# A change to a kernel

A Trainium2 kernel in Tile. Each change is traced through the code before it is run; then its result is given, and at the end why.

## The inputs

From the reference program:

~~~python
D_MODEL = 1024
BATCH = 1
SEQ = 256
DEPTH = 2
N_A_LAYERS = DEPTH // 2
N_B_LAYERS = DEPTH - N_A_LAYERS
EPS = 1e-6
NEG_INF = -1e30
ROPE_THETA = 10000.0
GLA_HEADS = 4
GLA_DK = D_MODEL // (2 * GLA_HEADS)
GLA_DV = D_MODEL // GLA_HEADS
GLA_GATE_RANK = 16
GLA_TAU = 16.0
GLA_CHUNK = 64
GLA_IN = 2 * GLA_HEADS * GLA_DK + 2 * GLA_HEADS * GLA_DV + GLA_GATE_RANK
NSA_HEADS = 16
NSA_KV_HEADS = 4
NSA_GROUP = NSA_HEADS // NSA_KV_HEADS
NSA_HEAD_DIM = D_MODEL // NSA_HEADS
CMP_BLOCK = 32
CMP_STRIDE = 16
CMP_HIDDEN = 4 * NSA_HEAD_DIM
SEL_BLOCK = 64
SEL_TOPK = 16
WINDOW = 512
NSA_QCHUNK = 32
NSA_IN = NSA_HEADS * NSA_HEAD_DIM + 3 * NSA_HEADS
NSA_KV_OUT = 6 * NSA_KV_HEADS * NSA_HEAD_DIM
FORCE_SCORE = 1e4
FFN_DIM = 2816
CONV_WIDTH = 3
gather_blocks = jax.vmap(jax.vmap(lambda blocks, ix: blocks[ix]))
DEPTH_2 = 1
CHUNK = 64
N_META = 16
D_MIX = D_MODEL
M_HEADS = 4
M_HEAD_DIM = (D_MIX // 2) // M_HEADS
M_WIDTH = M_HEADS * M_HEAD_DIM
CONV_W = 4
F_HEADS = 8
def setup_inputs(seed=0):
    out = dict(first_inputs(seed))
    for name, value in second_inputs(seed + 1).items():
        if name != "x":
            out[name + "_2"] = value
    return out
def setup_inputs(seed=0):
    import zlib
    import numpy as np
    out = dict(_drawn_inputs(seed))
    spreads = {}
    factors = {'gla_norm': 3.693,
     'kv_norm': 8.0,
     'cmp_pe_k': 8.0,
     'cmp_pe_v': 6.925,
     'norm_mix_2': 4.118,
     'b_igate_2': 64.0,
     'm_out_norm_2': 21.805,
     'f_q_norm_2': 8.0,
     'f_k_norm_2': 8.0,
     'norm_ffn_2': 22.996}
    for name, (base, spread) in spreads.items():
        noise = np.random.default_rng([zlib.crc32(name.encode()), seed]).standard_normal(out[name].shape)
        drawn = base * np.exp(spread * noise) if base else spread * noise
        out[name] = __import__('jax').numpy.asarray(drawn.astype(out[name].dtype))
    for name, factor in factors.items():
        out[name] = (out[name] * factor).astype(out[name].dtype)
    return out
~~~

## The kernel

This version passes the check below. Parts that the changes do not touch are left out, as marked.

~~~python
from contextlib import ExitStack
import concourse.bass as bass
import concourse.tile as tile
from concourse import mybir
F32 = mybir.dt.float32
F32R = mybir.dt.float32r
BF = mybir.dt.bfloat16
I32 = mybir.dt.int32
U32 = mybir.dt.uint32
AF = mybir.ActivationFunctionType
ALU = mybir.AluOpType
AX = mybir.AxisListType.X
PSUM = bass.MemoryType.PSUM
D = 1024
KT = 8
T = 256
NMETA = 16
L2 = T + NMETA
FF = 2816
NF = FF // 128
EPS = 1e-6
NEG = -1e30
class Pack:
    def __init__(self):
        self.parts, self.at, self.n = [], {}, 0
    def add(self, name, a):
        import numpy as np
        a = np.asarray(a, dtype=np.float32).reshape(128, -1)
        self.at[name] = (self.n, self.n + a.shape[1])
        self.n += a.shape[1]
        self.parts.append(a)
    def array(self):
        import numpy as np
        return np.ascontiguousarray(np.concatenate(self.parts, axis=1))
GAINS = ("mix0", "gla", "ffn0", "kv", "mix1", "ffn1", "fin", "mix2", "ffn2")
GLA_LEVELS = (64, 32, 16, 8, 4, 2, 1)
MASKED = (16, 8, 4, 2, 1)
def prep(inp):
# ... lines 39 to 41 left out
    def cols(v):
        return v.reshape(-1, 128).T
    def wunits(w):
        k, f = w.shape
        return np.ascontiguousarray(w.reshape(k // 128, 128, f // 128, 128).transpose(2, 1, 0, 3)).reshape(f // 128, 128, k)
    def tunits(w):
        k, f = w.shape
        return np.ascontiguousarray(w.reshape(k // 256, 2, 128, f // 512, 512).transpose(3, 0, 2, 1, 4)).reshape(f // 512 * (k // 256), 128, 1024)
    A = {}
# ... lines 51 to 64 left out
    PG = Pack()
# ... lines 66 to 83 left out
    PN = Pack()
# ... lines 85 to 87 left out
    PN.add("cos", np.tile(np.cos(ang), (4, 1)))
    PN.add("sin", np.tile(np.sin(ang), (4, 1)))
# ... lines 90 to 119 left out
    PM = Pack()
# ... lines 121 to 142 left out
class Net:
    RAW, SPL = 4, 4
    TT = ((0, 128), (128, 128))
    TM = ((0, NMETA), (NMETA, 128), (NMETA + 128, 128))
    def __init__(self, tc, A, at, stack):
# ... lines 148 to 156 left out
        self.pp = stack.enter_context(tc.tile_pool(name="ps", bufs=8, space=PSUM))
# ... lines 158 to 163 left out
    def pool(self, name, stack=None, side=None):
        return (stack or self.es).enter_context(self.tc.tile_pool(name=name, bufs=1, side=side, reuse_waits="tile"))
    def t(self, pool, shape, dt=F32, tag=None, bufs=None):
        self.k += 1
        kw = {}
        if tag:
            kw["tag"] = tag
        if bufs:
            kw["bufs"] = bufs
        return pool.tile(shape, dt, name=f"{tag or 'v'}_{self.k}", **kw)
    def ps(self):
        self.k += 1
        return self.pp.tile([128, 512], F32, name=f"ps_{self.k}", tag="ps")
    def consts(self, name, pool):
        n = self.A[name].shape[1]
        t = self.t(pool, [128, n])
        self.nc.scalar.dma_start(t, self.A[name])
        self.ctiles[name] = t
    def cc(self, what, src="c0"):
        a, b = self.at[src][what]
        return self.ctiles[src][:, a:b]
    def tick(self, n=1):
        for _ in range(n):
            while self.bg:
                try:
                    next(self.bg[0])
                    break
                except StopIteration:
                    self.bg.pop(0)
    def drain(self):
        while self.bg:
            self.tick()
    def unit(self, ap):
        nc = self.nc
        raw = self.t(self.wp, [128, 1024], F32, tag="raw", bufs=self.RAW)
        nc.sync.dma_start(raw, ap)
        hi = self.t(self.wp, [128, 1024], F32R, tag="whi", bufs=self.SPL)
        nc.scalar.activation(hi, raw, AF.Copy)
        lo = self.t(self.wp, [128, 1024], F32R, tag="wlo", bufs=self.SPL)
        nc.vector.tensor_sub(lo, raw, hi.bitcast(F32))
        return hi, lo
    def split(self, hi, lo, src):
        self.nc.scalar.activation(hi, src, AF.Copy)
        self.nc.vector.tensor_sub(lo, src, hi.bitcast(F32))
    def mm3(self, o, lh, ll, rh, rl, first, last):
        nc = self.nc
        nc.tensor.matmul(o, lh, rh, start=first, stop=False)
        nc.tensor.matmul(o, lh, rl, start=False, stop=False)
        nc.tensor.matmul(o, ll, rh, start=False, stop=last)
    def unit_w(self, ap, xh, xl, n, o):
        hi, lo = self.unit(ap)
        for k in range(KT):
            s = slice(k * 128, (k + 1) * 128)
            self.mm3(o, hi[:, s], lo[:, s], xh[:, k, :n], xl[:, k, :n], k == 0, k == KT - 1)
    def gemm_w(self, units, xh, xl, n, evac, per=1, ticks=1):
        p = None
        for i in range(units.shape[0]):
            if i % per == 0:
                p = self.ps()
            self.unit_w(units[i], xh, xl, n, p[:, (i % per) * n:(i % per) * n + n])
            self.tick(ticks)
            if i % per == per - 1:
                evac(i // per, p)
# ... lines 227 to 239 left out
    def root(self, pool, v, n, scale):
        r = self.t(pool, [128, n])
        self.nc.gpsimd.tensor_scalar(r, v, scale, EPS, op0=ALU.mult, op1=ALU.add)
        self.nc.gpsimd.tensor_tensor(r, r, self.neg[:, :n], op=ALU.pow)
        return r
# ... lines 245 to 258 left out
    def open_right(self, gains, extra=()):
        self.right = ExitStack()
        self.rp = self.pool(f"right{self.k}", self.right, "right")
        self.gains = {}
        for g in gains:
            t = self.gains[g] = self.t(self.rp, [128, D])
            i = GAINS.index(g)
            self.nc.scalar.dma_start(t, self.A["gains"][i:i + 1].to_broadcast([128, D]))
    def close_right(self):
        self.right.close()
    def xt(self, pool=None, n=T, tag="xt"):
        return [self.t(pool or self.ap, [128, KT, n], F32R, tag=tag + c, bufs=1) for c in "hl"]
    def turn_half(self, xn, hi, lo, k, at):
        p = self.ps()
        for j in range(4):
            self.nc.tensor.transpose(p[:, j * 128:(j + 1) * 128], xn[:, j * 128:(j + 1) * 128], self.ident)
        src = p.rearrange("p (k t) -> p k t", k=4)
        self.split(hi[:, k:k + 4, at:at + 128], lo[:, k:k + 4, at:at + 128], src)
    class Norm:
        def __init__(self, net, x, dests, at=0):
            self.n, self.x, self.dests, self.at = net, x, dests, at
            self.src = x
            self.ss = net.t(net.rp, [128, 4])
            self.xn = {}
        def half(self, t, g):
            return self.x[:, t, g * 512:(g + 1) * 512]
        def square(self, ss, t, g, x):
            sq = self.n.t(self.n.rp, [128, 512], BF, tag="sq", bufs=1)
            self.n.nc.vector.scalar_tensor_tensor(sq, x, 1.0 / D, x, op0=ALU.mult, op1=ALU.mult, accum_out=ss[:, 2 * t + g:2 * t + g + 1])
        def stat(self, t, g):
            self.square(self.ss, t, g, self.half(t, g))
        def pow(self, v):
            r = self.n.t(self.n.rp, [128, 1], tag="nr", bufs=4)
            self.n.nc.gpsimd.tensor_tensor(r, v, self.n.neg[:, 0:1], op=ALU.pow)
            return r
        def root(self, t):
            v = self.n.t(self.n.rp, [128, 1], tag="nv", bufs=4)
            self.n.nc.gpsimd.tensor_scalar(v, self.ss[:, 2 * t:2 * t + 1], self.ss[:, 2 * t + 1:2 * t + 2], EPS, op0=ALU.add, op1=ALU.add)
            return self.pow(v)
        def scale(self, t, i):
            for g in range(2):
                c = slice(g * 512, (g + 1) * 512)
                xn = self.xn[t, g, i] = self.n.t(self.n.rp, [128, 512], tag="xn", bufs=3)
                self.n.nc.vector.scalar_tensor_tensor(xn, self.src[:, t, c], self.rs[t], self.n.gains[self.dests[i][0]][:, c],
                                                      op0=ALU.mult, op1=ALU.mult)
        rs = {}
        def start(self, t):
            self.rs = {**self.rs, t: self.root(t)}
            self.scale(t, 0)
        def turn(self, t, g, i=0):
            _, hi, lo = self.dests[i]
            self.n.turn_half(self.xn[t, g, i], hi, lo, 4 * g, self.at + t * 128)
        def second(self):
            for t in range(2):
                self.scale(t, 1)
                yield
                for g in range(2):
                    self.turn(t, g, 1)
                    yield
    class Norm2(Norm):
        def __init__(self, net, x, dests, at):
            super().__init__(net, x, dests, at)
            self.s2 = net.t(net.rp, [128, 4])
            self.src = net.t(net.rp, [128, 2, D])
        def square(self, ss, t, g, x):
            sq = self.n.t(self.n.rp, [128, 512], BF, tag="sq", bufs=1)
            self.n.nc.scalar.activation(sq, x, AF.Square, scale=1.0 / 32.0, accum_out=ss[:, 2 * t + g:2 * t + g + 1])
        def stat(self, t, g):
            c = slice(g * 512, (g + 1) * 512)
            self.n.nc.vector.tensor_mul(self.src[:, t, c], self.half(t, g), self.n.gains["fin"][:, c])
            self.square(self.ss, t, g, self.half(t, g))
            self.square(self.s2, t, g, self.src[:, t, c])
        def root(self, t):
            nc = self.n.nc
            r = self.r = super().root(t)
            v = self.n.t(self.n.rp, [128, 1], tag="nv", bufs=4)
            nc.gpsimd.tensor_scalar(v, self.s2[:, 2 * t:2 * t + 1], self.s2[:, 2 * t + 1:2 * t + 2], r, op0=ALU.add, op1=ALU.mult)
            nc.gpsimd.tensor_scalar(v, v, r, EPS, op0=ALU.mult, op1=ALU.add)
            r2 = self.pow(v)
            nc.gpsimd.tensor_mul(r2, r2, r)
            return r2
        def start(self, t):
            super().start(t)
            self.n.nc.scalar.activation(self.x[:, t], self.src[:, t], AF.Copy, scale=self.r)
    def add_half(self, nrm, t, g, p):
        h = nrm.half(t, g)
        self.nc.vector.tensor_add(h, p, h)
        nrm.stat(t, g)
    class Residual:
        def __init__(self, net, units, xh, xl):
            self.n, self.units, self.xh, self.xl = net, units, xh, xl
            self.ps = None
            self.done = 0
        def prod(self, ps, t, u, un):
            hi, lo = un
            for j in range(2):
                k, s = 2 * u + j, slice(512 * j, 512 * j + 512)
                a = slice(t * 128, t * 128 + 128)
                self.n.mm3(ps[t], self.xh[:, k, a], self.xl[:, k, a], hi[:, s], lo[:, s], k == 0, k == KT - 1)
        def step(self):
            if not self.ps:
                self.ps = [self.n.ps() for _ in range(2)]
            un = self.n.unit(self.units[self.done])
            for t in range(2):
                self.prod(self.ps, t, self.done, un)
            self.done += 1
        def finish(self, nrm, fill=None):
            n = self.n
            while self.done < 4:
                self.step()
                n.tick()
            for t in range(2):
# ... lines 371 to 391 left out
        def prod(i):
            a = slice(tt[i][0], tt[i][0] + 128)
            for u in range(4):
                for j in range(2):
                    k, s = 2 * u + j, slice(512 * j, 512 * j + 512)
                    self.mm3(ps[i], xh[:, k, a], xl[:, k, a], un[u][0][:, s], un[u][1][:, s], k == 0, k == KT - 1)
        for i in range(len(tt) - 1):
            prod(i)
        def rest():
            prod(len(tt) - 1)
            return ps
# ... lines 403 to 419 left out
    def gla(self):
        nc = self.nc
        with ExitStack() as es:
# ... lines 423 to 439 left out
            E = {}
# ... lines 441 to 443 left out
            def view(a, m):
                return a.rearrange("p (n u m) -> p n u m", u=2, m=m)
# ... lines 446 to 465 left out
            def decay(m):
                n = 512 // m
                e = E[m] = self.t(sp, [128, 1024])
                ev, bv = view(e, m), view(bf, m)
                r = bv[:, :, 0, m - 1:m].to_broadcast([128, n, m])
                nc.vector.tensor_sub(ev[:, :, 0], r, bv[:, :, 0])
                nc.vector.tensor_sub(ev[:, :, 1], bv[:, :, 1], r)
                nc.scalar.activation(e, e, AF.Exp, scale=1.0 / 16.0)
            def evac_a(i, p):
                if i == 0:
                    nc.vector.tensor_copy(aT, p[:16, :T])
                    self.bg.append(decays())
                    return
                w, h = divmod(i - 1, 4)
                if w == 0:
                    nc.scalar.activation(qk[:, 0, h], p[:, :T], AF.Copy)
                else:
                    nc.scalar.activation(qk[:, 1, h], p[:, :T], AF.Copy, scale=128.0 ** -0.5)
# ... lines 484 to 562 left out
            def evac_b(g, ps):
                for t in range(2):
                    s = slice((g % 2) * 512, (g % 2) * 512 + 512)
                    if g < 2:
                        nc.scalar.activation(v[:, t, s], ps[t], AF.Copy)
                    else:
                        nc.scalar.activation(rg[:, t, s], ps[t], AF.Silu)
# ... lines 570 to 577 left out
    def ffn(self, l, after, lead):
        nc = self.nc
        with ExitStack() as es:
# ... lines 581 to 603 left out
            def prod(f, t, g):
                hi, lo = un[f]
                s, w = slice(t * 128, t * 128 + 128), slice(512 * g, 512 * g + 512)
                self.mm3(ps[t][g], gh[:, f, s], gl[:, f, s], hi[:, w], lo[:, w], f == 0, f == NF - 1)
            un = {}
            LAST = 4
# ... lines 610 to 641 left out
    def load_w1(self, i):
        if i < 8:
            n, i = "kv"[i // 4], i % 4
            w = self.w1[n, i] = self.t(self.rp, [128, 4, 256])
            self.nc.sync.dma_start(w, self.A[f"cw1{n}"][:, 4 * i:4 * i + 4])
    def before_nsa(self):
        self.open_right(["kv", "mix1"])
        self.consts("cn", self.kp)
        self.kh, self.kl = self.xt(self.rp, tag="kt")
        self.w1 = {}
        return lambda: self.Norm(self, self.x, [("kv", self.kh, self.kl), ("mix1", self.xh, self.xl)])
    def nsa(self):
        nc = self.nc
        cn = lambda n: self.cc(n, "cn")
        with ExitStack() as es:
# ... lines 657 to 672 left out
            gt = self.t(sp, [128, 2, 48])
            pcT = self.t(sp, [128, 2, T])
            mm = lambda o, l, rr, first=False, last=False: nc.tensor.matmul(o, l, rr, start=first, stop=last, skip_group_check=True)
            def rope(dst, raw):
                p = self.ps()
                nc.tensor.matmul(p, cn("rot"), raw.rearrange("p j t -> p (j t)"), start=True, stop=True)
                u = self.t(sp, [128, 2, T], tag="rp", bufs=1)
                nc.vector.tensor_mul(u, p.rearrange("p (j t) -> p j t", j=2), cn("sin")[:, None, :].to_broadcast([128, 2, T]))
                nc.gpsimd.tensor_mul(dst, raw, cn("cos")[:, None, :].to_broadcast([128, 2, T]))
                nc.vector.tensor_add(dst, dst, u)
            def rope_later(*a):
                yield
                rope(*a)
                yield
            xs = {}
            def spread(n, raw):
                yield
                xx = xs[n] = [self.t(sp, [128, 520]) for i in range(2)]
                nc.gpsimd.memset(xx[1][:, 512:], 0.0)
                for e in range(2):
                    p = self.ps()
                    nc.tensor.matmul(p, cn(f"dup{e}"), raw.rearrange("p j t -> p (j t)"), start=True, stop=True)
                    src = p.rearrange("p (j b s u) -> p j b s u", j=2, b=16, u=2)
                    for par in range(2):
                        r = slice(64 * par, 64 * par + 64)
                        for i in range(2):
                            nc.vector.tensor_add(xx[i][:, :512].rearrange("p (j e b s) -> p j e b s", j=2, e=2, s=8)[r, :, e],
                                                 src[r, :, :, :, par],
                                                 cn(f"pe{n}")[r, 8 * i:8 * i + 8][:, None, None, :].to_broadcast([64, 2, 16, 8]))
                yield
            def compress(n):
                xx = xs[n]
                ph = self.ps()
                for jj in range(16):
                    src = xx[jj // 8].rearrange("p (n s) -> p n s", s=8)[:, jj // 8:jj // 8 + 64, jj % 8]
                    for u in range(2):
                        mm(ph[:, u * 64:(u + 1) * 64], w1[n, jj // 4][:, jj % 4, u * 128:(u + 1) * 128], src, jj == u == 0, jj == 15)
                    if jj % 4 == 3:
                        yield
                gT = self.t(sp, [128, 2, 64], tag="geT", bufs=1)
                nc.scalar.activation(gT.rearrange("p u n -> p (u n)"), ph[:, :128], AF.Gelu_apprx_tanh)
                yield
                p = self.ps()
                if n == "k":
                    for u in range(2):
                        nc.tensor.matmul(p[:, :64], cn("w2k")[:, u * 128:(u + 1) * 128], gT[:, u], start=u == 0, stop=u == 1)
                    for par in range(2):
                        r = slice(64 * par, 64 * par + 64)
                        nc.vector.tensor_copy(kc[r, :, par, :15], p[r, :64].rearrange("p (j u n) -> p j u n", j=2, u=2)[:, :, par, :15])
                    yield
                    return
                for h in range(4):
                    for u in range(2):
                        nc.tensor.matmul(p[:15, h * 64:(h + 1) * 64], gT[:, u, h * 16:h * 16 + 15], cn("w2v")[:, u * 64:(u + 1) * 64],
                                         start=u == 0, stop=u == 1)
                nc.vector.tensor_copy(vc[:15], p[:15, :256])
                yield
                p = self.ps()
                nc.tensor.matmul(p[:, :256], cn("rep")[:16], vc, start=True, stop=True)
                for j in range(2):
                    nc.vector.tensor_mul(vblk[:, 4 * j:4 * j + 4],
                                         p[:, j * 128:(j + 1) * 128].rearrange("p (u d) -> p u d", u=2)[:, None].to_broadcast([128, 4, 2, 64]),
                                         cn("blk").rearrange("p (g u) -> p g u", u=2)[:, :, :, None].to_broadcast([128, 4, 2, 64]))
                yield
            def evac_kv(i, p):
                raw = self.t(sp, [128, 2, T], tag="kraw", bufs=2)
                nc.scalar.activation(raw.rearrange("p j t -> p (j t)"), p, AF.Copy)
                self.bg.insert(0, spread("kv"[i], raw) if i < 2 else rope_later(kT[:, i - 2], raw))
                if i < 2:
                    self.bg.append(compress("kv"[i]))
            ps = self.rest()
            for t in range(2):
                nc.scalar.activation(vs[:, t], ps[t], AF.Copy)
            sec = self.nrm.second()
            self.bg.append(sec)
            self.gemm_w(self.A["kv_a"], kh, kl, T, evac_kv, per=2, ticks=2)
            for _ in sec:
                pass
            p = self.ps()
            self.unit_w(self.A["nsa_q"][0], xh, xl, T, p[:, :T])
            def gates(p):
                e = self.t(sp, [48, T])
                nc.scalar.activation(e, p[:48, :T], AF.Exp, scale=-1.0)
                yield
                p = self.ps()
                for t in range(2):
                    nc.tensor.transpose(p[:, t * 48:(t + 1) * 48], e[:, t * 128:(t + 1) * 128], self.ident[:48, :48])
                gf = gt.rearrange("p t c -> p (t c)")
                nc.vector.tensor_scalar(gf, p[:, :96], 1.0, None, op0=ALU.add)
                nc.vector.reciprocal(gf, gf)
                yield
            self.bg.append(gates(p))
            def comp(j):
                pc = [self.ps() for _ in range(2)]
                ct = self.t(sp, [128, T], tag="ct", bufs=1)
                for i in range(2):
                    for g in range(2):
                        f = 2 * i + g
                        nc.tensor.matmul(pc[i][32 * f:32 * f + 32, :T], kc[:, j].rearrange("p u n -> p (u n)"), qT[:, 4 * j + f],
                                         start=True, stop=True, tile_position=(0, 32 * f))
                    a = slice(64 * i, 64 * i + 64)
                    nc.scalar.activation(ct[a], pc[i][a, :T], AF.Copy)
                yield
                p = self.ps()
                for t in range(2):
                    nc.tensor.transpose(p[:, t * 128:(t + 1) * 128], ct[:, t * 128:(t + 1) * 128], self.ident)
                sc = self.t(sp, [128, 2, 8, 16], tag="csc", bufs=1)
                full = [128, 2, 8, 16]
                m = self.t(sp, [128, 16], tag="cm", bufs=1)
                flat = sc.rearrange("p t h n -> p (t h) n")
                mk = lambda n: cn(n).rearrange("p (t n) -> p t n", t=2)[:, :, None].to_broadcast(full)
                mb = m[:, :, None].to_broadcast([128, 16, 16])
                nc.vector.tensor_add(sc, p[:, :256].rearrange("p (t h n) -> p t h n", t=2, h=8), mk("cmask"))
                nc.vector.tensor_reduce(m, flat, axis=AX, op=ALU.max)
                nc.vector.tensor_sub(flat, flat, mb)
                nc.scalar.activation(sc, sc, AF.Exp)
                yield
                nc.vector.tensor_mul(sc, sc, mk("cones"))
                nc.vector.tensor_reduce(m, flat, axis=AX, op=ALU.add)
                nc.vector.tensor_scalar(m, m, 1e-30, None, op0=ALU.max)
                nc.vector.reciprocal(m, m)
                m3 = m.rearrange("p (t h) -> p t h", t=2)
                nc.vector.tensor_mul(m3, m3, gt[:, :, 8 * j:8 * j + 8])
                nc.vector.tensor_mul(flat, flat, mb)
                yield
                p = self.ps()
                for t in range(2):
                    nc.tensor.transpose(p[:, t * 128:(t + 1) * 128], sc[:, t].rearrange("p h n -> p (h n)"), self.ident)
                nc.scalar.activation(pcT[:, j], p[:, :T], AF.Copy)
                yield
            S, SC, PT, PO, P0 = {}, {}, {}, {}, {}
            def scores(h):
                f, par = divmod(h, 2)
                j = f // 4
                r = slice(64 * par, 64 * par + 64)
                b1, b0 = self.ps(), self.ps()
                for br in range(2):
                    mm(b1[:, br * 256:(br + 1) * 256], qr[r, f, 128:], kT[r, br, j], br == 0)
                mm(b1.rearrange("p (u k) -> p u k", u=2)[:, :, 128:], bid, bcm[:, None, :].to_broadcast([128, 2, 128]), last=True)
                for br in range(2):
                    mm(b0[:, br * 128:(br + 1) * 128], qr[r, f, :128], kT[r, br, j, :128], br == 0)
                mm(b0[:, :256], bid, bcm[:, None, :].to_broadcast([128, 2, 128]), last=True)
                m = self.t(s2, [128, 2, 2], tag="sm", bufs=3)
                if par == 0:
                    SC[f] = self.t(s2, [128, 2, 2, 2], tag="ssum", bufs=3)
                s = SC[f]
                pr = {}
                for t, b, n in ((1, b1, 256), (0, b0, 128)):
                    bv = b[:, :2 * n].rearrange("p (u k) -> p u k", u=2)
                    nc.vector.tensor_reduce(m[:, t], bv, axis=AX, op=ALU.max)
                    nc.vector.tensor_scalar(m[:, t], m[:, t], -1.0, None, op0=ALU.mult)
                    q = pr[t] = self.t(s2, [128, 2, n], tag=f"p{t}", bufs=3)
                    for br in range(2):
                        nc.scalar.activation(q[:, br], bv[:, br], AF.Exp, bias=m[:, t, br:br + 1], accum_out=s[:, t, br, par:par + 1])
                S[h] = pr
                if par:
                    nc.vector.reciprocal(s, s)
                    nc.vector.tensor_mul(s, s, gt[:, :, 16:48].rearrange("p t (b f h) -> p t b f h", b=2, h=2)[:, :, :, f])
            def turned(h):
                f, par = divmod(h, 2)
                pr = S.pop(h)
                p1 = self.ps()
                for c in range(2):
                    for br in range(2):
                        nc.tensor.transpose(p1[:, (2 * c + br) * 128:(2 * c + br + 1) * 128], pr[1][:, br, c * 128:(c + 1) * 128], self.ident)
                if par == 0:
                    P0[f] = self.ps()
                p0 = P0[f]
                for br in range(2):
                    nc.tensor.transpose(p0[:, (2 * par + br) * 128:(2 * par + br + 1) * 128], pr[0][:, br], self.ident)
                t1 = PT[h] = self.t(s2, [128, 2, 2, 128], tag="pt1", bufs=3)
                nc.scalar.activation(t1.rearrange("p c u k -> p (c u k)"), p1, AF.Copy)
                if par:
                    t0 = PT[f, 0] = self.t(s2, [128, 2, 2, 128], tag="pt0", bufs=2)
                    nc.vector.tensor_copy(t0.rearrange("p h u k -> p (h u k)"), p0)
            def values(f):
                j = f // 4
                po = self.ps().rearrange("p (t u h d) -> p t u h d", t=2, u=2, h=2)
                t0 = PT.pop((f, 0))
                for par in range(2):
                    t1 = PT.pop(2 * f + par)
                    hk = 2 * j + par
                    for br in range(2):
                        c = slice(br * 256 + hk * 64, br * 256 + hk * 64 + 64)
                        mm(po[:, 1, br, par], t1[:, 0, br], vs[:, 0, c], par == br == 0)
                        mm(po[:, 1, br, par], t1[:, 1, br], vs[:, 1, c])
                        mm(po[:, 0, br, par], t0[:, par, br], vs[:, 0, c], last=True)
                u = self.t(s2, [128, 2, 2, 2, 64], tag="ou", bufs=2)
                fl = lambda a: a.rearrange("p t u h d -> p (t u h) d")
                nc.vector.tensor_mul(fl(u), fl(po), SC.pop(f).rearrange("p t u h -> p (t u h)")[:, :, None].to_broadcast([128, 8, 64]))
                o = PO[f] = self.t(s2, [128, 2, 128], tag="os", bufs=2)
                nc.gpsimd.tensor_add(o.rearrange("p t (h d) -> p t h d", h=2), u[:, :, 0], u[:, :, 1])
            def outs(f):
                o = PO.pop(f)
                p = self.ps()[:, :T]
                mm(p, vblk[:, f].rearrange("p u d -> p (u d)"), pcT[:, f // 4], True)
                for t in range(2):
                    mm(p[:, t * 128:(t + 1) * 128], o[:, t], self.ident, last=True)
                self.split(oh[:, f], ol[:, f], p)
            def heads():
                LA = 1
                for h in range(16 + 2 * LA + 3):
                    if h < 16:
                        scores(h)
                        yield
                    i = h - LA
                    if 0 <= i < 16:
                        turned(i)
                    i = h - LA - 2
                    if 0 <= i < 16 and i % 2 == 0:
                        values(i // 2)
                    i = h - LA - 4
                    if 0 <= i < 16 and i % 2 == 0:
                        outs(i // 2)
                    yield
            qu = self.A["nsa_q"][1:]
            qp = {}
            def query(f):
                i, j = divmod(f, 2)
                if j == 0:
                    qp[i] = self.ps()
                self.unit_w(qu[f], xh, xl, T, qp[i][:, j * T:(j + 1) * T])
                if j:
                    q = qT[:, 2 * i:2 * i + 2]
                    nc.scalar.activation(q.rearrange("p j t -> p (j t)"), qp.pop(i), AF.Copy, scale=0.125)
            def ropes(i):
                rope(qr[:, 2 * i:2 * i + 2], qT[:, 2 * i:2 * i + 2])
            for f in range(4):
                query(f)
                self.tick()
                if f == 2:
                    ropes(0)
            self.drain()
            self.close_right()
            self.open_right(["ffn1"])
            s2 = self.pool("nsa2", es)
            oh, ol = self.xt(s2)
            res = self.Residual(self, self.A["nsa_o"], oh, ol)
            c0, c1 = comp(0), comp(1)
            self.bg += [c0, c1]
            hg = heads()
            step = lambda: next(hg, None)
            query(4)
            ropes(1)
            self.tick()
            step()
            step()
            query(5)
            self.tick()
            step()
            step()
            self.tick()
            query(6)
            ropes(2)
            self.tick()
            step()
            step()
            query(7)
            self.tick()
            step()
            step()
            ropes(3)
            for h in range(4, 16):
                self.tick()
                step()
                step()
                if h in (8, 12, 15):
                    res.step()
            for _ in hg:
                pass
            nrm = self.Norm(self, self.x, [("ffn1", self.xh, self.xl)])
            res.finish(nrm)
    def before_mix2(self):
        nc = self.nc
        self.open_right(["fin", "mix2"])
        meta = self.t(self.rp, [NMETA, D])
        nc.scalar.dma_start(meta, self.A["meta"])
        def make():
            ss = self.t(self.rp, [NMETA, 1])
            sq = self.t(self.rp, [NMETA, D])
            nc.scalar.activation(sq, meta, AF.Square, accum_out=ss)
            r = self.rstd(self.rp, ss, 1, 1.0 / D)
            nc.vector.scalar_tensor_tensor(sq, meta, r, self.gains["mix2"][:NMETA], op0=ALU.mult, op1=ALU.mult)
            p = self.ps()
            for k in range(KT):
                nc.tensor.transpose(p[:, k * NMETA:(k + 1) * NMETA], sq[:, k * 128:(k + 1) * 128], self.ident[:NMETA, :NMETA])
            self.split(self.xh[:, :, :NMETA], self.xl[:, :, :NMETA], p[:, :KT * NMETA].rearrange("p (k t) -> p k t", k=KT))
            return self.Norm2(self, self.x, [("mix2", self.xh, self.xl)], NMETA)
        return make
    def mix2(self):
        nc = self.nc
        cm = lambda n: self.cc(n, "cm")
        with ExitStack() as es:
            sp = self.pool("mix2", es)
            self.consts("cm", sp)
            bcm = self.t(sp, [128, 128], BF)
            bid = self.t(sp, [128, 128], BF)
            nc.gpsimd.tensor_copy(bcm, cm("causal"))
            nc.gpsimd.tensor_copy(bid, self.ident)
            sel = self.t(sp, [128, 12], F32R)
            nc.vector.tensor_copy(sel, cm("sel"))
            gqk = self.t(sp, [128, 1])
            nc.vector.scalar_tensor_tensor(gqk, cm("g_q"), 0.125, cm("g_k"), op0=ALU.mult, op1=ALU.mult)
            xh, xl = self.xh, self.xl
            TM = self.TM
            G = self.t(sp, [128, L2])
            Gh = self.t(sp, [128, L2], F32R)
            Gl = self.t(sp, [128, L2], F32R)
            gT = self.t(sp, [128, 3, 128])
            ones = self.t(sp, [128, L2])
            nc.gpsimd.memset(ones, 1.0)
            fkT = self.t(sp, [128, 4, L2])
            fqT = self.t(sp, [128, 4, T])
            fv = self.t(sp, [128, 3, 512])
            mT = self.t(sp, [128, 8, L2])
            mv = self.t(sp, [128, 3, 4, 129])
            so = self.t(sp, [128, 2, 512])
            nc.gpsimd.memset(mv[:, :, :, 128:129], 1.0)
            yh, yl = self.xt(sp)
            E = [self.t(sp, [128, 4, T]) for _ in range(3)]
            STEPS = ((NMETA, 0), (128, 0), (128, 128))
            def gates(p):
                zb = self.t(sp, [128, L2])
                e = self.t(sp, [128, L2])
                nc.scalar.activation(zb, p[:, :L2], AF.Identity, bias=cm("bias"))
                nc.scalar.activation(e, zb, AF.Abs)
                nc.scalar.activation(e, e, AF.Exp, scale=-1.0)
                nc.scalar.activation(e, e, AF.Ln, bias=1.0)
                nc.vector.scalar_tensor_tensor(e, zb, 0.0, e, op0=ALU.min, op1=ALU.subtract)
                nc.vector.tensor_tensor_scan(G, ones, e, 0.0, op0=ALU.mult, op1=ALU.add)
                b0 = self.t(sp, [4, L2])
                nc.vector.tensor_copy(b0, G[32:36])
                nc.vector.tensor_sub(G[0:4], zb[0:4], b0)
                nc.vector.tensor_tensor_scan(b0, ones[0:4], G[0:4], 0.0, op0=ALU.mult, op1=ALU.max)
                nc.vector.tensor_copy(G[96:100], b0)
                self.split(Gh, Gl, G)
                for _ in range(4):
                    yield
                p = self.ps()
                for i, (a, n) in enumerate(TM):
                    nc.tensor.transpose(p[:n, i * 128:(i + 1) * 128], G[:, a:a + n], self.ident)
                nc.vector.tensor_copy(gT[:, 1:], p[:, 128:384].rearrange("p (i c) -> p i c", i=2))
                nc.vector.tensor_copy(gT[:NMETA, 0], p[:NMETA, 0:128])
                yield
                for h2 in range(2):
                    p = self.ps()
                    for j in range(2):
                        h = 2 * h2 + j
                        sl = sel[:, 8 + h:9 + h].to_broadcast([128, 128])
                        o = p[:, j * T:(j + 1) * T]
                        nc.tensor.matmul(o, sl, Gh[:, NMETA:], start=True, stop=False)
                        nc.tensor.matmul(o, sl, Gl[:, NMETA:], start=False, stop=True)
                        for i, (rows, c0) in enumerate(STEPS):
                            nc.vector.tensor_scalar(E[i][:rows, h, c0:], o[:rows, c0:], gT[:rows, i, h:h + 1], 0.0,
                                                    op0=ALU.subtract, op1=ALU.max)
                    yield
            def weights():
                for i, (rows, c0) in enumerate(STEPS):
                    e = E[i][:rows, :, c0:]
                    nc.scalar.activation(e, e, AF.Exp, scale=-1.0)
                    if i:
                        d = E[i][:, :, c0:c0 + 128]
                        nc.gpsimd.tensor_mul(d, d, cm("upper")[:, None, :].to_broadcast([128, 4, 128]))
                yield
                for h in range(4):
                    p, pm = self.ps(), self.ps()
                    q = mT[:, h, NMETA:]
                    nc.tensor.matmul(pm[:NMETA, :T], mT[:, 4 + h, :NMETA], q, start=True, stop=True)
                    nc.tensor.matmul(p[:, :T], mT[:, 4 + h, NMETA:NMETA + 128], q, start=True, stop=True)
                    nc.tensor.matmul(p[:, T:T + 128], mT[:, 4 + h, NMETA + 128:], q[:, 128:], start=True, stop=True)
                    for (rows, c0), e, src in zip(STEPS, E, (pm[:NMETA, :T], p[:, :T], p[:, T:T + 128])):
                        e = e[:rows, h, c0:]
                        nc.vector.scalar_tensor_tensor(e, src, 128.0 ** -0.5, e, op0=ALU.mult, op1=ALU.mult)
                    yield
            cq = cm("cqk").rearrange("p (f j) -> p f j", j=4)
            def evac_w(i, p):
                if i == 0:
                    self.bg.append(gates(p))
                    return
                i -= 1
                w = cq[:, i]
                o = self.t(sp, [128, L2], tag="cv", bufs=2)
                s = p[:, :L2]
                nc.scalar.activation(o, s, AF.Copy, scale=w[:, 3:4])
                for j in (2, 1, 0):
                    d = 3 - j
                    nc.vector.scalar_tensor_tensor(o[:, d:], s[:, :L2 - d], w[:, j:j + 1], o[:, d:], op0=ALU.mult, op1=ALU.add)
                nc.scalar.activation(mT[:, i], o, AF.Silu)
            def head_norm(ps, tt, dst, gain):
                n = len(tt)
                ss = self.t(sp, [128, n, 8])
                for i, p in enumerate(ps):
                    sq = self.t(sp, [128, 512], tag="fsq", bufs=2)
                    nc.scalar.activation(sq, p, AF.Square)
                    nc.vector.tensor_reduce(ss[:, i], sq.rearrange("p (h d) -> p h d", h=8), axis=AX, op=ALU.add)
                r = self.rstd(sp, ss.rearrange("p i h -> p (i h)"), 8 * n, 1.0 / 64)
                fs = []
                for i, p in enumerate(ps):
                    f = self.t(sp, [128, 8, 64], tag="fn", bufs=3)
                    nc.vector.tensor_mul(f, p.rearrange("p (h d) -> p h d", h=8),
                                         r[:, 8 * i:8 * i + 8][:, :, None].to_broadcast([128, 8, 64]))
                    fs.append(f)
                yield
                o = 0
                for f, (a, m) in zip(fs, tt):
                    q = self.ps()
                    for j in range(4):
                        nc.tensor.transpose(q[:, j * 128:j * 128 + m], f[:m, 2 * j:2 * j + 2].rearrange("p h d -> p (h d)"),
                                            self.ident[:m, :m])
                    src = q.rearrange("p (j t) -> p j t", j=4)[:, :, :m]
                    if gain is None:
                        nc.scalar.activation(dst[:, :, o:o + m], src, AF.Copy)
                    else:
                        nc.scalar.activation(dst[:, :, o:o + m], src, AF.Copy, scale=gain)
                    o += m
                yield
            mm = lambda o, l, rr, first=False, last=False: nc.tensor.matmul(o, l, rr, start=first, stop=last, skip_group_check=True)
            FP, FT, FO = {}, {}, {}
            def fox(h):
                f, par = divmod(h, 2)
                r = slice(64 * par, 64 * par + 64)
                b = self.ps()
                o1, o0 = b[:, :L2], b[:, L2:L2 + 144]
                mm(o1, fqT[r, f, 128:], fkT[r, f], True)
                mm(o0, fqT[r, f, :128], fkT[r, f, :144])
                sl = sel[:, h:h + 1].to_broadcast([128, 128])
                for gg in (Gh, Gl):
                    mm(o1, sl, gg)
                    mm(o0, sl, gg[:, :144])
                mm(o1[:, 144:], bid, bcm)
                mm(o0[:, 16:], bid, bcm, last=True)
                m = self.t(sp, [128, 2], tag="fm", bufs=3)
                s = self.t(sp, [128, 2], tag="fs", bufs=3)
                nc.vector.tensor_reduce(m[:, 1:], o1, axis=AX, op=ALU.max)
                nc.vector.tensor_reduce(m[:, :1], o0, axis=AX, op=ALU.max)
                nc.vector.tensor_scalar(m, m, -1.0, None, op0=ALU.mult)
                pp = self.t(sp, [128, 416], tag="fp", bufs=3)
                for t, (u, w) in enumerate(((L2, 144), (0, L2))):
                    nc.scalar.activation(pp[:, u:u + w], b[:, u:u + w], AF.Exp, bias=m[:, t:t + 1], accum_out=s[:, t:t + 1])
                nc.vector.reciprocal(s, s)
                for t, (u, w) in enumerate(((L2, 144), (0, L2))):
                    nc.vector.tensor_scalar(pp[:, u:u + w], pp[:, u:u + w], s[:, t:t + 1], None, op0=ALU.mult)
                FP[h] = pp
            def fox_t(h):
                pp = FP.pop(h)
                q, q2 = self.ps(), self.ps()
                nc.tensor.transpose(q2[:NMETA, 0:128], pp[:, L2:L2 + 16], self.ident)
                nc.tensor.transpose(q2[:NMETA, 128:256], pp[:, 0:16], self.ident)
                nc.tensor.transpose(q[:, 0:128], pp[:, L2 + 16:], self.ident)
                nc.tensor.transpose(q[:, 128:256], pp[:, 16:144], self.ident)
                nc.tensor.transpose(q[:, 256:384], pp[:, 144:L2], self.ident)
                pt = self.t(sp, [128, 384], tag="fpt", bufs=3)
                pm = self.t(sp, [NMETA, 256], tag="fpm", bufs=3)
                nc.scalar.activation(pt, q[:, :384], AF.Copy)
                nc.vector.tensor_copy(pm, q2[:NMETA, :256])
                FT[h] = pt, pm
            def fox_v(h):
                f, par = divmod(h, 2)
                pt, pm = FT.pop(h)
                if par == 0:
                    FO[f] = self.ps()
                po = FO[f]
                r = slice(64 * par, 64 * par + 64)
                c = slice(64 * h, 64 * h + 64)
                mm(po[r, :T], fv[:, 1, c], pt[:, :256], True)
                mm(po[r, 128:T], fv[:, 2, c], pt[:, 256:])
                mm(po[r, :T], fv[:NMETA, 0, c], pm, last=True)
                if par == 1:
                    self.split(yh[:, 4 + f], yl[:, 4 + f], FO.pop(f)[:, :T])
            def foxes():
                for h in range(10):
                    if h < 8:
                        fox(h)
                    if 2 <= h:
                        fox_v(h - 2)
                    if 1 <= h < 9:
                        fox_t(h - 1)
                    yield
# ... lines 1151 to 1195 left out
            def evac_fv(g, ps):
                for i in range(3):
                    nc.scalar.activation(fv[:, i], ps[i], AF.Copy)
            def evac_mv(g, ps):
                for i in range(3):
                    nc.scalar.activation(mv[:, i, :, :128], ps[i].rearrange("p (h d) -> p h d", h=4), AF.Copy)
            def evac_mo(g, ps):
                for i in range(2):
                    nc.scalar.activation(so[:, i], ps[i], AF.Exp, scale=-1.0)
                    nc.vector.tensor_scalar(so[:, i], so[:, i], 1.0, None, op0=ALU.add)
                    nc.vector.reciprocal(so[:, i], so[:, i])
# ... lines 1207 to 1218 left out
            self.open_right(["ffn2"])
            res = self.Residual(self, self.A["m_o"], yh, yl)
            fx = foxes()
            for i, _ in enumerate(fx):
                self.tick()
                if i in (2, 5, 7, 9):
                    res.step()
            self.drain()
            nrm = self.Norm(self, self.x, [("ffn2", self.xh, self.xl)])
            res.finish(nrm)
    def peer(self, out):
        nc = self.nc
        NB = 16
        x, xh, xl = self.x, self.xh, self.xl
        with ExitStack() as es:
# ... lines 1234 to 1240 left out
            H = {}
            def hq(q):
                if q not in H:
                    H[q] = self.t(hb if q == 2 else hp, [128, 32, T], tag="H", bufs=1 if q == 2 else 2)
                return H[q]
            def u_pair(c):
                p = self.ps()
                for j in range(2):
                    self.unit_w(self.A["p_u"][2 * c + j], xh, xl, T, p[:, j * T:(j + 1) * T])
                    self.tick()
                q, i = divmod(2 * c, 32)
                nc.scalar.activation(hq(q)[:, i:i + 2].rearrange("p i t -> p (i t)"), p, AF.Gelu)
            ys = {}
            VL = 4
            def v_prod(c, un, w, t, g):
                s, d = slice(t * 128, t * 128 + 128), slice(512 * g, 512 * g + 512)
                self.mm3(ys[t, g], w[0][:, s], w[1][:, s], un[0][:, d], un[1][:, d], c == 0, c == 127)
            def v_load(c, bufs=2):
                un = self.unit(self.A["p_v"][c])
                if not ys:
                    for t in range(2):
                        for g in range(2):
                            ys[t, g] = self.ps()
                w = [self.t(sp, [128, T], F32R, tag="W" + k, bufs=VL) for k in "hl"]
                self.split(*w, H[c // 32][:, c % 32])
                return un, w
            def v_chunk(c):
                un, w = v_load(c)
                for t in range(2):
                    for g in range(2):
                        v_prod(c, un, w, t, g)
            def gates_batch(half, b, op):
# ... lines 1273 to 1276 left out
                B = self.t(op, [128, 128, NB], BF, tag="B", bufs=1)
# ... lines 1278 to 1305 left out
                def top16(v, ix, src, n):
                    nc.vector.max(v[:, 0:8], src)
                    nc.vector.max_index(ix[:, 0:8], v[:, 0:8], src)
                    rest = self.t(kp, [128, n], tag=f"rest{n}", bufs=2)
                    nc.vector.match_replace(rest, v[:, 0:8], src, -3.0e38)
                    nc.vector.max(v[:, 8:16], rest)
                    nc.vector.max_index(ix[:, 8:16], v[:, 8:16], rest)
# ... lines 1313 to 1407 left out
            def phase(fs, half=None):
                n = len(fs)
                bb = list(range(T // NB)) if half is not None else []
                for i, f in enumerate(fs):
                    f()
                    while bb and len(bb) > (T // NB) * (n - 3 - i) / (n - 2):
                        gates_batch(half, bb.pop(0), op)
            U = lambda a, b: [lambda c=c: u_pair(c) for c in range(a, b)]
            V = lambda a, b: [lambda c=c: v_chunk(c) for c in range(a, b)]
# ... lines 1417 to 1431 left out
def tile_network(tc, A, at, out):
    with ExitStack() as es:
        n = Net(tc, A, at, es)
        n.begin()
        n.gla()
        with ExitStack() as es2:
            n.kp = n.pool("nsac", es2)
            n.ffn(0, n.before_nsa, lambda: n.lead(A["kv_b"], n.kh, n.kl, n.TT))
            n.nsa()
        n.ffn(1, n.before_mix2, lambda: n.lead(A["m_t"], n.xh, n.xl, n.TM))
        n.mix2()
        n.peer(out)
def kernel(**inputs):
# ... lines 1445 to 1450 left out
    A = {k[3:]: nc.dram_tensor(k, v.shape, mybir.dt.from_np(v.dtype), kind="ExternalInput").ap() for k, v in arrays.items()}
    out = nc.dram_tensor("out_x", (T, D), F32, kind="ExternalOutput").ap()
# ... lines 1453 to 1457 left out
~~~

## The check

Each version is built for the chip and then run in the instruction-level simulator with its race detector on. The run must end, and the outputs must be finite and agree with the reference within bounds. A version can fail by a data race, a semaphore race, a deadlock, NaN or inf, wrong values, a read of memory that it has not written, or a refusal by the build. The simulator fills memory that was never written with NaN and refuses most reads of bytes that still belong to an earlier tile. Tile gives a tile its slot at its first write; tiles of one tag take their slots in the order in which the code first writes them, while other ready work may be reordered; a deadlock over slots is found when the kernel is built. The race detector takes semaphore waits and drains, with what follows from them, as order. Queue order serves between TensorE's matmuls and transposes, except in the row-tile case below; on another engine it does not order a compute instruction's write after an earlier compute instruction's read, whatever the distance. It also counts as data races, when nothing orders them, two engines on one PSUM bank and 32-partition quadrant, reads included; two matmuls from different row tiles of one tiling mode into one bank and quadrant; and two Pool instructions in which different Q7 cores both read or both write the same 16 partitions, the cores being counted from each operand's start partition. A wait on an engine's compute instruction covers its earlier compute instructions. Most reads of SBUF or PSUM bytes last written under another tensor's name are refused, padding included.

## Change 1, to the kernel above

~~~diff
--- before.py
+++ after.py
@@ -870,7 +870,7 @@
                     mm(p[:, t * 128:(t + 1) * 128], o[:, t], self.ident, last=True)
                 self.split(oh[:, f], ol[:, f], p)
             def heads():
-                LA = 1
+                LA = 2
                 for h in range(16 + 2 * LA + 3):
                     if h < 16:
                         scores(h)
@@ -884,6 +884,8 @@
                     i = h - LA - 4
                     if 0 <= i < 16 and i % 2 == 0:
                         outs(i // 2)
+                        if i in (2, 6, 10):
+                            res.step()
                     yield
             qu = self.A["nsa_q"][1:]
             qp = {}
@@ -936,8 +938,6 @@
                 self.tick()
                 step()
                 step()
-                if h in (8, 12, 15):
-                    res.step()
             for _ in hg:
                 pass
             nrm = self.Norm(self, self.x, [("ffn1", self.xh, self.xl)])
~~~

### Trace

1. The diff, hunk by hunk.
 - `LA = 1` becomes `LA = 2`. This moves `turned`, `values` and `outs` later relative to `scores`, and changes the trip count. Tags touched: `p0`, `p1`, `ssum`, `sm`, `pt0`, `pt1`, `ou`, `os`, and `ps`.
 - `res.step()` enters `heads` after `outs(i // 2)` for i in (2, 6, 10). It touches `res.ps` (2 banks), `raw`/`whi`/`wlo`, `oh` and `ol`.
 - The calls at h in (8, 12, 15) are removed from the driver loop.

2. Trip count. `range(16 + 2 * LA + 3)` is 0..22. The last `turned(15)` falls at h=17, `values(7)` (i=14) at h=18, and `outs(7)` (i=14) at h=20. All heads are served, and trips 21 and 22 are empty. `for _ in hg` runs the remainder before `res.finish(nrm)`.

3. Dictionary order. `values(f)` runs at h=2f+4 and pops `PT[(f,0)]`, `PT[2f]` and `PT[2f+1]`. `turned(2f+1)` ran at h=2f+3 and set the last of these. `SC[f]` is complete after `scores(2f+1)`. `outs(f)` at 2f+6 pops `PO[f]`, set at 2f+4. No key is missing.

4. Do three `p0`/`p1` slots suffice when `scores(h)` precedes `turned(h-2)`? At h=2, heads 0, 1 and 2 hold them, then `turned(0)` reads head 0. At h=3, `scores(3)` takes head 0's slot, whose transposes are already in the code. At h=15, heads 13, 14 and 15 are live and head 12 was turned at trip 14. Exactly three, and the slot awaited always belongs to earlier work.

5. `ssum`, bufs=3: at h=4 `scores(4)` first writes SC[2] while SC[0] and SC[1] live, and `values(0)` follows in that trip. SC[3] comes at h=6, after SC[0]'s last read. At h=14 SC[7] needs SC[4], read by `values(4)` at h=12. It fits with none spare. `sm` is read only inside `scores`.

6. The later tags depend on distances from `turned`, which are unchanged. `pt1`: at h=4, `turned(2)` is the third tile after heads 0 and 1, then `values(0)` frees two. `pt0`: f=0 is written at h=3 and f=1 at h=5, while `values(0)` is at h=4. `os`: at h=6 `values(1)` writes the second tile, then `outs(0)` frees the first; the third comes at h=8. `ou` dies within `values`, after its Pool add.

7. PSUM, 8 slots. Could the residual's two long-lived banks plus the rest block? Before trip 8, the held banks are `P0[f]` from trip 2f+2 to 2f+3 and a `qp` bank between paired queries. At trip 8 the order is b1, b0, p1, P0[3], po, p, then two for `res.ps`. Only P0[3] and `res.ps` stay held, 3 banks. Every other tile is evacuated by instructions already written, so trip 9's b1, b0 and p1 get slots. During trips 0..3, `qp` adds one and the `comp` pair two, with no residual banks yet. No wait points forward to an unissued release.

8. Does `res.step()` read `oh` columns already written? Step 0 has k=0,1, and i=2 means `outs(1)` was just emitted. Step 1 has k=2,3, after `outs(3)` at i=6 (h=12). Step 2 has k=4,5, after `outs(5)` at i=10 (h=16). In each case `self.split(oh[:, f], ol[:, f], p)` precedes the matmuls in the code, and Tile turns that into a semaphore wait. Step 3, k=6,7, runs in `finish` after `outs(7)`.

9. Is `res` bound inside `heads`? It is a local of `nsa`, assigned before `hg = heads()` and the first `next`. The third call moves from the driver after trip 15 to trip 16, in the draining loop. Three steps still run; `self.done` is 3 at `finish`, whose while loop supplies the fourth.

10. Does the accumulation survive other matmuls in between? `res.ps` owns its two banks, opened with `k == 0`. The Trainium skill's PSUM page says a first-matmul flag clears bits only in the bank it writes, so other banks' groups leave these partial sums alone.

11. `comp` against later readers. `pcT[:, 0]` is filled at the fourth tick, before trip 2, while `outs(0)` is now at trip 6. `comp(1)` takes ticks 5 to 8, ending before trip 6; `outs(4)` is at trip 14. `scores` reads `qr` at the same trips as before: f=2 at trip 4 after `ropes(1)`, f=6 at trip 12 after `ropes(3)`.

12. Weight tiles: each step calls `unit` once and consumes the pair at once for both t, so four `raw`/`whi`/`wlo` slots suffice. No tile grows, and no operand changes engine or dtype. The unseen body of `finish` receives the same state.

13. Forecast: the riskiest access is `scores(h)` taking the third `p0`/`p1` and `ssum` slots before the older head is consumed. It closes because `turned(h-3)` and `values(f-3)` stand in earlier trips. The `oh` reads close through the preceding `split`. A pass is expected.

Verdict before the run: it passes the check (chance of passing: 95 in 100).

### Result

The version passed the check.

## Why change 1 passed

A near version read memory that it had not written, or went out of bounds:

~~~text
RuntimeError: Attempt to read data for sbuf tensor xth_629_4011 (id: 524) accessed memory that's potentially conflicting with
  - v_80_492 (line 173, 
~~~

From that version to this one:

~~~diff
--- before.py
+++ after.py
@@ -885,4 +885,6 @@
                     if 0 <= i < 16 and i % 2 == 0:
                         outs(i // 2)
+                        if i in (2, 6, 10):
+                            res.step()
                     yield
             qu = self.A["nsa_q"][1:]
@@ -937,6 +939,4 @@
                 step()
                 step()
-                if h in (9, 13, 15):
-                    res.step()
             for _ in hg:
                 pass
~~~

The place most likely to break is the third residual step. `Residual.prod` with `u` = 2 reads `k` = 4 and 5, and column 5 of `oh` and `ol` is written by `outs(5)`. That call is emitted when `i = h - LA - 4` equals 10, which with `LA = 2` is trip 16. Here `res.step()` stands directly after `outs(i // 2)` for `i in (2, 6, 10)`, so the write precedes the read in the code and Tile can make it a dependency.

The near version had the same `LA = 2` but called `res.step()` from the driver at `h in (9, 13, 15)`. Steps 0 and 1 were safe: `outs(1)` is in trip 8 and `outs(3)` in trip 12. The third call came after trip 15, when only `outs(4)` had been emitted. The matmuls therefore read column 5 unwritten. The message names an `xth` tile, the tag that `self.xt(s2)` gives `oh`, over bytes of `v_80_492`. That it is column 5 is likely; the message prints no index.

With `LA = 1` the passing kernel emitted `outs(5)` in trip 15, just before its driver call. The rule comes from the check's text and the message: most reads of bytes last written under another tensor's name are refused, and this matmul read was one of them.

On a chip. No chip run of this version is shown, and a pass in the simulator leaves that open.

The trace in hindsight. Step 8 decided it: it pairs each residual step with the last column it needs, and puts `outs(5)` at trip 16. Step 9 adds that the third call moves from trip 15 to trip 16. The near version's third call also stood after trip 15, and of the three calls that differ it is the only one that came too early. Step 13 ranks the `p0`/`p1` and `ssum` slots as the riskiest and the `oh` reads second; the near run shows the `oh` reads broke. The pass settles, for the simulator, the slot and bank questions of steps 4 to 7. Step 12 leans on the left-out rest of `finish`, whose incoming state is unchanged.

To carry over. When a pipeline's lookahead grows, recompute the trip that emits each producer and compare it with every consumer placed by a fixed trip number outside the generator. Tile orders a read only after writes already emitted in the code.
